# A change to a kernel

A Trainium2 kernel in raw Bass. Each change is traced through the code before it is run; then its result is given, and at the end why.

## The inputs

From the reference program:

~~~python
D_MODEL = 1024
BATCH = 1
SEQ = 1024
DEPTH = 1
DEC_BATCH = 1
DEC_SEQ = 64
PAST_LEN = 512
CHUNK = 64
D_MIX = D_MODEL
D_SSM = D_MIX // 2
D_CONV = D_MIX - D_SSM
SSM_GROUP = 16
N_SSM_GROUPS = D_SSM // SSM_GROUP
SSM_STATE = 64
CONV_WIDTH = 3
CONV_HEADS = 8
D_PROJ = D_SSM + 3 * D_CONV
N_EXPERTS = 64
TOP_K = 6
N_EXPERT_GROUPS = 8
TOPK_GROUPS = 4
D_EXPERT = 256
D_SHARED = D_EXPERT
ROUTED_SCALE = 2.5
MOE_BLOCK = 128
DEEPNORM_ALPHA = (2.0 * DEPTH) ** 0.25
DEEPNORM_BETA = (8.0 * DEPTH) ** -0.25
LN_EPS = 1e-5
RMS_EPS = 1e-6
kernel_name = 'hybrid_s5_shortconv_moe_stream'
~~~

The reference program's inputs, by name, type and shape:

~~~text
x_prompt: float32 [1, 1024, 1024]
x_sample: float32 [1, 64, 1024]
state_ssm_re: float32 [1, 1, 32, 64]
state_ssm_im: float32 [1, 1, 32, 64]
cache_conv: float32 [1, 1, 2, 512]
ln_in_g: float32 [1024]
ln_in_b: float32 [1024]
w_in: float32 [1, 1024, 2048]
lam_re: float32 [1, 32, 64]
lam_im: float32 [1, 32, 64]
log_dt: float32 [1, 32]
ssm_b_re: float32 [1, 32, 64, 16]
ssm_b_im: float32 [1, 32, 64, 16]
ssm_c_re: float32 [1, 32, 16, 64]
ssm_c_im: float32 [1, 32, 16, 64]
ssm_d: float32 [1, 512]
w_glu: float32 [1, 512, 512]
b_glu: float32 [1, 512]
conv_w: float32 [1, 3, 512]
beta_ssm: float32 [1, 512]
beta_conv: float32 [1, 512]
w_out: float32 [1, 1024, 1024]
ln1_g: float32 [1, 1024]
ln1_b: float32 [1, 1024]
w_router: float32 [1, 1024, 64]
router_bias: float32 [1, 64]
w_gate: float32 [1, 64, 1024, 256]
w_up: float32 [1, 64, 1024, 256]
w_down: float32 [1, 64, 256, 1024]
ws_gate: float32 [1, 1024, 256]
ws_up: float32 [1, 1024, 256]
ws_down: float32 [1, 256, 1024]
ln2_g: float32 [1, 1024]
ln2_b: float32 [1, 1024]
~~~

## The kernel

This version passes the check below. Parts that the changes do not touch are left out, as marked.

~~~python
from contextlib import ExitStack
import numpy as np
import concourse.bass as bass
from concourse import mybir
ALU = mybir.AluOpType
ACT = mybir.ActivationFunctionType
F32 = mybir.dt.float32
F32R = mybir.dt.float32r
I32 = mybir.dt.int32
BF16 = mybir.dt.bfloat16
P = 128
D = 1024
KD = D // P
N_PROMPT = 1024
N_SAMPLE = 64
N_TOK = N_PROMPT + N_SAMPLE
N_TILES = (N_TOK + P - 1) // P
LAST_ROWS = N_TOK - (N_TILES - 1) * P
ROWS = N_TILES * P
D_HALF = 512
KH = D_HALF // P
GROUPS = 32
GC = 16
STATE = 64
GT = P // GC
T = 8
NK = N_TOK // T
# ... lines 28 to 31 left out
TOP_K = 6
# ... lines 33 to 44 left out
CW = 384
TOK_CHUNKS = [(0, CW), (CW, CW), (2 * CW, N_TOK - 2 * CW)]
# ... lines 47 to 56 left out
U_WIDE = 3
# ... lines 58 to 67 left out
    def link(ins, sem=own):
        count[sem] = count.get(sem, 0) + 1
        ins.then_inc(sem, 1)
        eng.wait_ge(sem, count[sem])
# ... lines 72 to 82 left out
    def sb(self, name, shape, dt=F32, side=None):
        return self.ctx.enter_context(self.nc.sbuf_tensor(f"{self.stage}_{name}", shape, dt, side=side))
    def ps(self, name, shape, dt=F32):
        return self.ctx.enter_context(self.nc.psum_tensor(f"{self.stage}_{name}", shape, dt))
    def sem(self, name):
        self.sems.append(self.nc.alloc_semaphore(f"{self.stage}_{name}"))
        return self.sems[-1]
# ... lines 90 to 93 left out
def trunk_stage(nc, io, keep, co):
    with ExitStack() as ctx:
# ... lines 96 to 102 left out
        eps = m.sb("eps", [P, 1])
# ... lines 104 to 125 left out
        s_ln, s_par, s_b, s_c = m.sem("ln"), m.sem("par"), m.sem("b"), m.sem("c")
# ... lines 127 to 142 left out
        def _(sp):
# ... lines 144 to 153 left out
            for dst, src in ((lng, io.ln_in_g), (lnb, io.ln_in_b)):
                sp.dma_start(dst[:, :], src.partition_broadcast(P)).then_inc(s_ln, 16)
# ... lines 156 to 188 left out
        def _(act):
# ... lines 190 to 192 left out
            for k, (src, order) in enumerate((
                    (lr, (0, 1)), (li, (0, 1)), (h0, (0, 1)), (h0, (1, 0)))):
                slot = (0, 1, 3, 4)[k]
                for dst, s in dup(rows[:, slot, :], src, order):
                    act.dma_start(dst, s).then_inc(s_par, 16)
            with nc.allow_non_contiguous_dma(reason="a column of step sizes"):
                act.dma_start(ldt[:, :], io.log_dt.rearrange("a g -> g a")).then_inc(s_par, 16)
            def stats_of(i):
# ... lines 201 to 203 left out
                act.activation(neg[:, i:i + 1], sums[:, i:i + 1], ACT.Copy, scale=-1.0 / D).then_inc(s_neg, 1)
# ... lines 205 to 207 left out
            def std(i):
                act.wait_ge(s_square, i + 1)
                act.activation(rs[:, i:i + 1], squares[:, i:i + 1], ACT.Sqrt, bias=eps[:, 0:1],
                               scale=1.0 / D).then_inc(s_std, 1)
# ... lines 212 to 223 left out
            def u_out(n):
                ch, c = u_parts[n]
                lo, ln = TOK_CHUNKS[ch]
                act.wait_ge(s_u, n + 1)
                dst = ut[:, c % U_WIDE, :].rearrange("p (s k) -> p k s", s=T)
                if c >= U_WIDE and ch == 0:
                    act.wait_ge(co.s_uout[c - U_WIDE], 16)
                act.activation(dst[:, lo // T:(lo + ln) // T, :],
                               pu[:, n % 3, 0:ln].rearrange("p (k s) -> p k s", s=T), ACT.Copy).then_inc(s_uact, 1)
# ... lines 233 to 248 left out
            act.activation(co.decay[:, :], t[:, 1, :], ACT.Exp, scale=float(T)).then_inc(s_mag, 1)
# ... lines 250 to 306 left out
        def _(pe):
# ... lines 308 to 317 left out
            def u_part(n):
                ch, c = u_parts[n]
                lo, ln = TOK_CHUNKS[ch]
                pe.wait_ge(co.s_wl, c + 1)
                pe.wait_ge(s_low, min(6 * (ch + 1), 2 * N_TILES))
# ... lines 323 to 326 left out
                for j, (a, b) in enumerate(terms):
                    mm = pe.matmul(pu[:, n % 3, 0:ln], a, b, start=(j == 0), stop=(j == len(terms) - 1))
                mm.then_inc(s_u, 1)
# ... lines 330 to 355 left out
        def _(v):
            link = chain(v, s_v)
            tt, ts, stt = v.tensor_tensor, v.tensor_scalar, v.scalar_tensor_tensor
            def low(i):
                w = P if i < N_TILES - 1 else LAST_ROWS
                for half in range(2):
# ... lines 362 to 364 left out
                    tt(co.hT_l[at], pst[:, n % 3, :, 0:w], co.hT_h[at].bitcast(F32), ALU.subtract).then_inc(s_low, 1)
            def low_w(i):
                v.wait_ge(co.s_wh, i + 1)
                tt(co.win_l[:, i % SPLIT_RING, :, :], co.win[:, i % IN_RING, :, :],
                   co.win_h[:, i % SPLIT_RING, :, :].bitcast(F32), ALU.subtract).then_inc(co.s_wl, 1)
# ... lines 370 to 388 left out
            v.sem_inc(s_rows, 1)
# ... lines 390 to 477 left out
            v.sem_inc(s_bsw, 1)
# ... lines 479 to 488 left out
def mixing_stage(nc, io, keep, co):
    with ExitStack() as ctx:
# ... lines 491 to 516 left out
        sb = m.ps("ssm", [P, 4, 512])
        misc = m.ps("misc", [P, 512])
        s_small, s_const = m.sem("small"), m.sem("const")
# ... lines 520 to 542 left out
        def _(sp):
# ... lines 544 to 555 left out
            with nc.allow_non_contiguous_dma(reason="per-channel rows"):
                sp.dma_start(cacheT[:, :, 0], io.cache_conv[0, 0, 0].rearrange("(c p) -> p c", p=P)).then_inc(s_small, 16)
                sp.dma_start(cacheT[:, :, 1], io.cache_conv[0, 0, 1].rearrange("(c p) -> p c", p=P)).then_inc(s_small, 16)
                for k in range(3):
                    sp.dma_start(taps[:, :, k], io.conv_w[0, k].rearrange("(c p) -> p c", p=P)).then_inc(s_small, 16)
            sp.dma_start(dd[:, :, :], io.ssm_d[0].rearrange("(g c) -> g c", c=GC).partition_broadcast(GC)).then_inc(s_small, 16)
# ... lines 562 to 592 left out
            sp.wait_ge(s_cvout, 16 * 4 * KH)
            sp.wait_ge(s_yout, 16 * T * KH)
            sp.wait_ge(s_ycout, 16 * KH)
        @block.scalar
        def _(act):
# ... lines 598 to 603 left out
            for kind, c in order:
                if kind in column and IN_TILES.index((kind, c)) + 2 < len(IN_TILES):
                    high(IN_TILES.index((kind, c)) + 2)
                if kind in ("v", "gb"):
                    for (lo, ln) in TOK_CHUNKS:
# ... lines 609 to 611 left out
                        if kind == "v":
                            dst = v_sb[:, lo:lo + ln]
                            if c and lo == 0:
                                act.wait_ge(s_cv, c)
                        else:
                            dst = gb[:, lo:lo + ln]
                            if c and lo == 0:
                                act.wait_ge(s_ycout, 16 * c)
                        act.activation(dst, src, ACT.Copy).then_inc(s_pact, 1)
# ... lines 621 to 637 left out
        def _(pool):
# ... lines 639 to 648 left out
            pool.wait_ge(s_small, 16 * 6)
# ... lines 650 to 683 left out
        def _(pe):
            pn = 0
            for kind, c in order:
                if kind in column:
                    i = IN_TILES.index((kind, c))
                    pe.wait_ge(co.s_wl, i + 1)
                    for lo, ln in TOK_CHUNKS:
# ... lines 691 to 694 left out
                        for j, (a, b) in enumerate(terms):
                            mm = pe.matmul(proj[:, pn % 3, 0:ln], a, b, start=(j == 0), stop=(j == len(terms) - 1))
                        mm.then_inc(s_proj, 1)
# ... lines 698 to 706 left out
                if kind == "S":
                    pe.wait_ge(s_c, c + 1)
                    for h in range(2):
                        for q in range(4):
                            gi = 4 * h + q
                            mm = pe.matmul(sb[0:GC, 2 + h, q * P:(q + 1) * P], co.bb[:, GT * c + gi, :],
                                           c1[:, gi, 0:T * GC], start=True, stop=True)
                    mm.then_inc(s_k, 1)
                    pe.wait_ge(s_bt, 6 * (c + 1))
                    pe.wait_ge(s_uin, 16 * T * (c + 1))
                    for j, (g0, gn) in enumerate(TRIPLES):
# ... lines 718 to 725 left out
                        for q in range(gn):
                            mm = pe.matmul(sb[:, b, q * NK:(q + 1) * NK], btsw[:, g0 + q, :], u[:, g0 + q, :],
                                           start=True, stop=True)
                        mm.then_inc(s_bu, 1)
                if kind == "Y":
                    pe.wait_ge(s_toep, 16 * T * (c + 1))
                    pe.wait_ge(s_rot, c + 1)
                    for j, (g0, gn) in enumerate(TRIPLES):
                        for q in range(gn):
# ... lines 735 to 737 left out
                            mm = pe.matmul(o, c2[:, gi, :], hs[:, gi, :], start=False, stop=True)
                        mm.then_inc(s_y, 1)
            pe.wait_ge(s_fin, KH)
            for k in range(2):
                pe.matmul(misc[0:GROUPS, k * P:(k + 1) * P], fin[:, k, 0, :], keep.ident[:, :], start=True, stop=False)
                mm = pe.matmul(misc[0:GROUPS, k * P:(k + 1) * P], fin[:, k, 1, :], swap[:, :], start=False, stop=True)
            mm.then_inc(s_finp, 1)
        @block.vector
        def _(v):
            link = chain(v, s_v)
            tt, ts, stt = v.tensor_tensor, v.tensor_scalar, v.scalar_tensor_tensor
            v.wait_ge(s_small, 16 * 6)
# ... lines 750 to 842 left out
            def low_w(i):
                v.wait_ge(co.s_wh, i + 1)
                tt(co.win_l[:, i % SPLIT_RING, :, :], co.win[:, i % IN_RING, :, :],
                   co.win_h[:, i % SPLIT_RING, :, :].bitcast(F32), ALU.subtract).then_inc(co.s_wl, 1)
            low_w(U_FIRST + 1)
            for kind, c in order:
                if kind in column and IN_TILES.index((kind, c)) + 2 < len(IN_TILES):
                    low_w(IN_TILES.index((kind, c)) + 2)
# ... lines 851 to 861 left out
def output_stage(nc, io, keep, rt):
    with ExitStack() as ctx:
        m = Pools(nc, ctx, "out")
        w = Names()
        w.eps = m.sb("eps", [P, 2])
        w.rr = m.sb("rr", [P, N_TILES, 2])
        with ExitStack() as early:
            a = Pools(nc, early, "out")
            w.out_raw = a.sb("wo_raw", [P, KD, D], F32, "right")
        with ExitStack() as early:
            a = Pools(nc, early, "out")
            w.out_l, w.out_h = (a.sb(n, [P, KD, D], F32R, "right") for n in ("wo_l", "wo_h"))
        rt.raw_up = rt.pool.sb("raw_up", [P, UP_SLOTS, 2, KD, D_EXP], F32, "right")
        rt.raw_dn = rt.pool.sb("raw_dn", [P, DN_SLOTS, 2, D], F32, "right")
        project_stage(nc, io, keep, w, rt)
def project_stage(nc, io, keep, w, rt):
    with ExitStack() as ctx:
        m = Pools(nc, ctx, "proj")
        gT, ycT = keep.gT, keep.ycT
        lng, lnb = rt.raw_dn[:, 0, 0, :], rt.raw_dn[:, 0, 1, :]
        in_h, in_l = m.sb("in_h", [P, 2, KD, P], F32R), m.sb("in_l", [P, 2, KD, P], F32R)
        res = m.sb("res", [P, D])
        x, ax = rt.raw_dn[:, down_slot(0), :, :], rt.raw_dn[:, down_slot(1), :, :]
        w_rt = m.sb("w_rt", [P, KD, N_EXP])
# ... lines 886 to 889 left out
        NE, NG = N_EXP, N_EGRP
# ... lines 891 to 898 left out
        spare = keep.small[:, :]
# ... lines 900 to 902 left out
        bias, base = spare[:, (TOP_K + 4) * NE:(TOP_K + 5) * NE], m.sb("base", [P, NE])
# ... lines 904 to 913 left out
        dst = m.sb("dst", [P, N_TILES, TOP_K], I32)
        eo, jo, over, before = (m.sb(n, [P, 1]) for n in ("eo", "jo", "over", "before"))
        whole, uslot, odd, both, in0, in1 = (m.sb(n, [P, 1]) for n in ("whole", "uslot", "odd", "both", "in0", "in1"))
# ... lines 917 to 919 left out
        with ExitStack() as gate:
            ga = Pools(nc, gate, "glu")
            gn = ga.sb("gn", [P, KH, N_TOK])
# ... lines 923 to 929 stand in the diff
            ra = Pools(nc, raws, "raw")
# ... lines 931 to 948 stand in the diff
        s_tok, s_acc = [m.sem("tok0"), m.sem("tok1")], [m.sem("acc0"), m.sem("acc1")]
        s_inh, s_inl, s_po, s_z, s_zd, s_std, s_neg, s_x = (
            m.sem(n) for n in ("inh", "inl", "po", "z", "zd", "std", "neg", "x"))
# ... lines 952 to 954 left out
        s_bias, s_const = m.sem("bias"), m.sem("const")
        s_mask, s_rank, s_key, s_dst, s_count, s_put = (
            m.sem(n) for n in ("mask", "rank", "key", "dst", "count", "put"))
        s_hot, s_order, s_idx = m.sem("hot"), m.sem("order"), m.sem("idx")
        s_at, s_eo, s_t, s_lists, s_turned = (m.sem(n) for n in ("at", "eo", "t", "lists", "turned"))
# ... lines 960 to 966 stand in the diff
        def added(n):
            return (KH - 1) * (n // KH) + n % KH
        def chunk_of(q):
            return q * P // CW
        def rows_of(q):
            return LAST_ROWS if q == LAST else P
        def tile_of(q):
            return slice(q % N_TILES * P, q % N_TILES * P + rows_of(q))
        @block.sync
        def _(sp):
# ... lines 977 to 985 left out
            def prefetch(e):
                if e >= 2:
                    sp.wait_ge(rt.up_in[e % 2], 32 * (e // 2) + 32 * (e % 2))
                for side, src in enumerate((io.w_gate, io.w_up)):
                    sp.dma_start(rt.raw_up[:, e, side, :, :],
# ... lines 991 to 997 stand in the diff
                sp.dma_start(beta[:, KH:KD], io.beta_conv[0].rearrange("(c p) -> p c", p=P)).then_inc(s_small, 16)
            for k in range(KD):
                sp.dma_start(w.out_raw[:, k, :], io.w_out[0, k * P:(k + 1) * P, :]).then_inc(s_wo[k], 16)
                if k % 2:
                    c = k // 2
                    sp.dma_start(ycT[:, c, 0:N_TOK], io.yc[c * P:(c + 1) * P, :]).then_inc(s_yc[c], 16)
            sp.dma_start(res[:, :], io.resid[0:P, :]).then_inc(s_res, 16)
# ... lines 1005 to 1014 stand in the diff
            for k in range(2):
                sp.dma_start(dn_raw[:, k, :], io.ws_down[0, k * P:(k + 1) * P, :]).then_inc(s_wd, 16)
            for i in range(1, N_TILES):
# ... lines 1018 to 1020 left out
            sp.sem_inc(rt.up_in[1], 32)
            sp.sem_inc(rt.down_in[1], 16)
# ... lines 1023 to 1036 left out
        def _(act):
            def gelu(ch, c):
                lo, ln = TOK_CHUNKS[ch]
                steps = slice(lo // T, (lo + ln) // T)
                act.wait_ge(s_y[c], 16)
                act.activation(gn[:, c, lo:lo + ln].rearrange("p (k s) -> p s k", s=T),
                               gT[:, c, 0:N_TOK].rearrange("p (s k) -> p s k", s=T)[:, :, steps],
                               ACT.Gelu_apprx_tanh).then_inc(s_gelu, 1)
            def sigmoid(n):
                ch, mo = glu[n]
                lo, ln = TOK_CHUNKS[ch]
                act.wait_ge(s_glu, n + 1)
                if n >= 2:
                    act.wait_ge(s_mix, n - 1)
                act.activation(sig[:, n % 2, 0:ln], pl[:, n % 4, 0:ln], ACT.Sigmoid,
                               bias=bglu[:, mo:mo + 1]).then_inc(s_sig, 1)
            def square(n):
                ch, mo = glu[n]
                lo, ln = TOK_CHUNKS[ch]
                act.wait_ge(s_mix, n + 1)
                if n >= 3:
# ... lines 1058 to 1063 stand in the diff
                               scale=beta[:, k:k + 1]).then_inc(s_who, 1)
            def shared_high(j):
                raw, hi, _ = SHARED[j]
                if j < N_UP:
                    act.wait_ge(s_wi, 32)
# ... lines 1069 to 1078 stand in the diff
                    for c in range(KH):
                        act.wait_ge(s_yc[c], 16)
                if N_TILES + 2 > q >= 2:
                    act.wait_ge(s_po, 2 * (q - 1))
                elif q >= N_TILES + 2:
                    act.wait_ge(s_up, q - N_TILES - 1)
                if q >= N_TILES:
                    act.wait_ge(s_xt, 2 * (q - N_TILES + 1))
                n = rows_of(q)
                for part, src in enumerate((gT, ycT)):
# ... lines 1089 to 1096 stand in the diff
                                   ACT.Copy).then_inc(s_xt, 1)
            def normalise(i):
                act.wait_ge(s_zd, i + 1)
                act.activation(rs[:, 0:1], mv[:, 1:2], ACT.Sqrt, bias=w.eps[:, 1:2]).then_inc(s_std, 1)
                act.wait_ge(s_zd, i + 1)
                act.activation(rs[:, 1:2], mv[:, 0:1], ACT.Copy, scale=-1.0).then_inc(s_neg, 1)
# ... lines 1103 to 1133 left out
            act.wait_ge(s_ready, 1)
            for ch, c in passes:
                gelu(ch, c)
            act.wait_ge(s_small, 48)
            for n in range(len(glu)):
                sigmoid(n)
                if n:
                    square(n - 1)
                if n < KD:
# ... lines 1143 to 1153 stand in the diff
                if i >= 2:
                    gate(i - 2)
                in_high(i + 1)
# ... lines 1157 to 1163 stand in the diff
            turned(LAST - 1)
            normalise(LAST)
            silu(0)
# ... lines 1167 to 1185 left out
        def _(pool):
            link = chain(pool, s_pool)
            bound = pool.to_reg(SLOT_ROWS - 1)
            link(pool.memset(ssq[:, :, N_TOK:], 0.0))
            link(pool.memset(ones[:, :], 1.0))
# ... lines 1191 to 1205 stand in the diff
            link(pool.iota(dst[:, 0, :], pattern=[[0, TOP_K]], base=0, channel_multiplier=1))
            link(pool.tensor_copy(row[:, :], dst[:, 0, :]))
            link(pool.memset(sel[:, NE:], BIG))
# ... lines 1209 to 1217 left out
            def put(i):
                pool.wait_ge(s_dst, i + 1)
                for k in range(TOP_K):
# ... lines 1221 to 1229 stand in the diff
            pool.wait_ge(s_put, 16 * TOP_K * N_TILES)
            pool.indirect_dma_start(out=lists.rearrange("p s w -> p (s w)"), out_offset=None,
                                    in_=io.slots.rearrange("(r s) w -> r (s w)", s=P),
# ... lines 1233 to 1245 left out
        def _(pe):
            def split_product(out, a, b, free):
                (ah, al), (bh, bl) = a, b
                terms = [(s[:, k, :], t[:, k, free]) for k in range(ah.shape[1])
                         for s, t in ((ah, bh), (ah, bl), (al, bh))]
# ... lines 1251 to 1272 stand in the diff
            def project(i, h):
                n = 2 * i + h
                pe.wait_ge(s_inl, i + 1)
                if n == 0:
                    pe.wait_ge(s_wlo, KD)
                if n < 2:
                    pe.wait_ge(s_sig, len(glu) - 2 + 2 * n)
                if n >= 2:
                    pe.wait_ge(s_z, n - 1)
                for part in range(2):
                    ks = slice(KH * part, KH * (part + 1))
                    mm = split_product(po[:, n % 2, part, :], (in_h[:, i % 2, ks, :], in_l[:, i % 2, ks, :]),
                                       (w.out_h[:, ks, :], w.out_l[:, ks, :]), slice(512 * h, 512 * (h + 1)))
                mm.then_inc(s_po, 1)
            def turn_x(i):
                pe.wait_ge(s_x, i + 1)
                for h in range(2):
                    if i:
                        pe.wait_ge(s_xt, 2 * (i - 1) + h + 1)
                    for k in range(4):
                        tr = pe.transpose(pt[:, h, k * P:(k + 1) * P], x[:, i % 2, (4 * h + k) * P:(4 * h + k + 1) * P],
                                          keep.ident[:, :])
                    tr.then_inc(s_tr, 1)
            def route(i):
# ... lines 1297 to 1301 left out
                for k in range(KD):
                    src = (gT, ycT)[k // KH]
                    mm = pe.matmul(pm[:, 0:NE], src[:, k % KH, i * P:(i + 1) * P], w_rt[:, k, :], start=(k == 0),
                                   stop=(k == KD - 1))
                mm.then_inc(s_rl, 1)
# ... lines 1307 to 1313 stand in the diff
                mm = pe.matmul(pg[:, 0:NE], upper[:, :], mask_b[:, i, :], start=True, stop=(i == 0))
                for j in range(i):
                    mm = pe.matmul(pg[:, 0:NE], ones_b[:, :], mask_b[:, j, :], start=False, stop=(j == i - 1))
                mm.then_inc(s_rank, 1)
            def count():
                pe.wait_ge(s_mask, N_TILES)
                pe.wait_ge(s_xt, 2 * N_TILES)
                for j in range(N_TILES):
                    mm = pe.matmul(pt[:, 0, 0:NE], ones_b[:, :], mask_b[:, j, :], start=(j == 0),
                                   stop=(j == N_TILES - 1))
                mm.then_inc(s_count, 1)
            def up(j):
                q = N_TILES + j
                pe.wait_ge(s_inl, q + 1)
                if j == 0:
                    pe.wait_ge(s_wls, N_UP)
# ... lines 1330 to 1333 left out
                split_product(po[:, 0, j % 2, :], (in_h[:, q % 2, :, :], in_l[:, q % 2, :, :]), (w.in_h, w.in_l),
                              slice(0, 2 * D_EXP)).then_inc(s_up, 1)
            def turn_hid(j):
# ... lines 1337 to 1341 left out
                for k in range(2):
                    tr = pe.transpose(pm[:, 128 + k * P:128 + (k + 1) * P], hid[:, k * P:(k + 1) * P], keep.ident[:, :])
                tr.then_inc(s_ht, 1)
            def down(j):
# ... lines 1346 to 1348 left out
                else:
                    pe.wait_ge(s_z, 2 * N_TILES)
                    pe.wait_ge(s_wls, len(SHARED))
                for h in range(2):
                    mm = split_product(po[:, 1, h, :], (hid_h, hid_l), (w.dn_h, w.dn_l), slice(512 * h, 512 * (h + 1)))
                mm.then_inc(s_pd, 1)
# ... lines 1355 to 1358 left out
            def turn_tables():
                pe.wait_ge(s_eo, 1)
                for k, col in enumerate((in0, in1, uslot, dslot)):
                    tr = pe.transpose(pt[0:1, 0, k * P:(k + 1) * P], col[:, 0:1], keep.ident[:, :])
                tr.then_inc(s_t, 1)
            def turn_lists():
                pe.wait_ge(s_lists, 16)
# ... lines 1366 to 1383 stand in the diff
            rank(LAST - 6)
            route(LAST - 1)
            turn_hid(0)
# ... lines 1387 to 1407 left out
        def _(v):
            link = chain(v, s_v)
            tt, ts, stt = v.tensor_tensor, v.tensor_scalar, v.scalar_tensor_tensor
            def in_low(q):
                n = rows_of(q)
                for part, src in enumerate((gT, ycT)):
                    ks = slice(KH * part, KH * (part + 1))
                    v.wait_ge(s_inh, 2 * q + part + 1)
                    low = tt(in_l[:, q % 2, ks, 0:n], src[:, :, tile_of(q)], in_h[:, q % 2, ks, 0:n].bitcast(F32),
                             ALU.subtract)
                low.then_inc(s_inl, 1)
            def total(i, h):
                n = 2 * i + h
                cols = slice(512 * h, 512 * (h + 1))
# ... lines 1422 to 1429 left out
                link(stt(out=z, in0=po[:, n % 2, 0, :], scalar=w.rr[:, i, 0:1], in1=res[:, cols],
                         op0=ALU.mult, op1=ALU.add))
                link(stt(out=z, in0=po[:, n % 2, 1, :], scalar=w.rr[:, i, 1:2], in1=z, op0=ALU.mult, op1=ALU.add), s_z)
# ... lines 1433 to 1435 left out
            def norm(i):
                v.wait_ge(s_std, i + 1)
                v.wait_ge(s_neg, i + 1)
                link(v.reciprocal(rs[:, 0:1], rs[:, 0:1]))
# ... lines 1440 to 1445 left out
            def choose_groups(i):
# ... lines 1447 to 1450 left out
                link(tt(sel[:, 0:NE], sc[:, i % 2, :], bias, ALU.add))
# ... lines 1452 to 1462 left out
            def choose_experts(i):
# ... lines 1464 to 1469 left out
                v.sem_inc(s_mask, 1)
# ... lines 1471 to 1474 left out
                link(v.reciprocal(wsum[:, :], wsum[:, :]))
# ... lines 1476 to 1491 left out
            def hid_low(j):
                v.wait_ge(s_hh, j + 1)
                tt(hid_l[:, :, :], pm[:, 128:384].rearrange("p (k t) -> p k t", k=2), hid_h[:, :, :].bitcast(F32),
                   ALU.subtract).then_inc(s_hl, 1)
            def spread(kind, k):
# ... lines 1497 to 1499 left out
                link(v.reciprocal(many[:, k:k + 1], many[:, k:k + 1]))
                link(ts(same, same, 0.5, many[:, k:k + 1], ALU.subtract, ALU.mult))
                link(tt(kind, kind, same, ALU.mult))
            def diagonal(out, values):
                link(tt(cmp[0:NE, :], values[0:NE, :], keep.ident[0:NE, 0:NE], ALU.mult))
                link(v.reduce_sum(out[0:NE, :], cmp[0:NE, :], axis=mybir.AxisListType.X))
            def order_experts():
# ... lines 1507 to 1510 left out
                link(ts(nblk, nblk, ROUND, None, ALU.subtract))
# ... lines 1512 to 1530 left out
            def block_rows():
# ... lines 1532 to 1539 left out
                link(tt(jo[:, :], row[:, 0:1], before[:, :], ALU.subtract))
# ... lines 1541 to 1549 left out
            def block_counts():
                for slot, n in ((uslot, UP_SLOTS), (dslot, DN_SLOTS), (odd, 2)):
                    link(ts(whole[:, :], eo[:, :], 1.0 / n, 0.5 / n - 0.5, ALU.mult, ALU.add))
                    link(ts(whole[:, :], whole[:, :], ROUND, None, ALU.add))
                    link(ts(whole[:, :], whole[:, :], ROUND, None, ALU.subtract))
# ... lines 1555 to 1568 left out
            def mixed(n):
                ch, mo = glu[n]
                lo, ln = TOK_CHUNKS[ch]
                v.wait_ge(s_sig, n + 1)
                tt(gT[:, mo, lo:lo + ln], gn[:, mo, lo:lo + ln], sig[:, n % 2, 0:ln], ALU.mult).then_inc(s_mix, 1)
            def add_square(n):
                ch, mo = glu[n]
                lo, ln = TOK_CHUNKS[ch]
                v.wait_ge(s_sq, n + 1)
                if mo:
                    if n >= 2:
                        v.wait_ge(s_added, added(n - 1))
                    tt(ssq[:, 0, lo:lo + ln], ssq[:, 0, lo:lo + ln], sq[:, n % 2, 0:ln], ALU.add).then_inc(s_added, 1)
            def out_low(k):
# ... lines 1583 to 1590 stand in the diff
                    add_square(n - 1)
                if n < KD:
# ... lines 1593 to 1601 stand in the diff
                if i >= 3:
# ... lines 1603 to 1612 stand in the diff
            choose_experts(LAST - 2)
            in_low(LAST + 2)
            norm(LAST)
            hidden(0)
# ... lines 1617 to 1658 left out
def expert_stage(nc, io, keep, rt):
    with ExitStack() as ctx:
        m = Pools(nc, ctx, "moe")
        raw_up, raw_dn = rt.raw_up, rt.raw_dn
        up_h, up_l = m.sb("up_h", [P, 2, 2, KD, D_EXP], F32R), m.sb("up_l", [P, 2, 2, KD, D_EXP], F32R)
        idx_g, idx_s = m.sb("idx_g", [P, 2], I32), m.sb("idx_s", [P, 2], I32)
        xg = m.sb("xg", [P, 2, D])
        x_h, x_l = m.sb("x_h", [P, 2, KD, P], F32R), m.sb("x_l", [P, 2, KD, P], F32R)
# ... lines 1667 to 1672 left out
        eps, warm = m.sb("eps", [P, 1]), m.sb("warm", [P, 1])
# ... lines 1674 to 1689 left out
        s_lng, s_lnb, s_eps, s_sum, s_mean, s_square, s_neg, s_std, s_y, s_out, s_v = (
            m.sem(n) for n in ("lng", "lnb", "eps", "sum", "mean", "square", "neg", "std", "y", "out", "vch"))
# ... lines 1692 to 1697 left out
        total = [piece(t) for t in range(N_TILES)]
        lng, lnb = piece(12), piece(13)
        y_tail = [first_acc[N_TILES - 1], total[N_TILES - 1]]
# ... lines 1701 to 1731 left out
        def _(sp):
            def gate_up(e, slot, odd, until):
                expert = entry(sp, ORDER, e, N_EXP - 1)
                wait(sp, up_l_done, until)
                sp.sem_inc(sp_go, 1)
                wait(sp, up_in[odd], e * 16 + 16 * odd)
                sp.sem_inc(sp_go, 1)
# ... lines 1739 to 1741 left out
            def down(e, slot, odd, until):
                expert = entry(sp, ORDER, e, N_EXP - 1)
                wait(sp, dn_l_done, until)
                sp.sem_inc(sp_go, 1)
                wait(sp, down_in[odd], e * 8 + 8 * odd)
                sp.sem_inc(sp_go, 1)
# ... lines 1748 to 1773 left out
            sp.sem_inc(sp_go, 1)
# ... lines 1775 to 1777 left out
            sp.sem_inc(sp_go, 1)
# ... lines 1779 to 1784 left out
            sp.sem_inc(sp_go, 1)
            for i in range(N_TILES):
                sp.dma_start(total[i], io.acc[1][i * P:(i + 1) * P, :]).then_inc(s_x[i], 16)
                if EARLY <= i + EARLY - 1 < N_TILES:
                    load_first(i + EARLY - 1)
            for i in range(N_TILES):
                sp.wait_ge(s_y, i + 1)
                if i < N_TILES - 1:
                    sp.dma_start(io.out_y_p[0, i * P:(i + 1) * P, :], total[i]).then_inc(s_out, 16)
                else:
                    sp.dma_start(io.out_y_s[0], total[i][0:LAST_ROWS, :]).then_inc(s_out, 16)
            sp.wait_ge(s_out, 16 * N_TILES)
        @block.scalar
        def _(act):
# ... lines 1799 to 1806 left out
            def up_high_first(n, par, entries):
# ... lines 1808 to 1810 left out
                act.sem_inc(act_go, 1)
                wait(act, up_in[1], in1 * 2)
                act.sem_inc(act_go, 1)
# ... lines 1814 to 1838 left out
            def down_high(n, par, entries):
# ... lines 1840 to 1842 left out
                act.sem_inc(act_go, 1)
                wait(act, down_in[1], in1)
                act.sem_inc(act_go, 1)
                act.activation(dn_h[:, :, :], raw_dn[:, bass.ds(slot, 1), :, :].rearrange("p a k n -> p (a k) n"),
                               ACT.Copy).then_inc(dn_h_done, 1)
            def tail_high(n, k):
# ... lines 1849 to 1851 left out
                act.sem_inc(act_go, 1)
                wait(act, down_in[1], in1)
                act.sem_inc(act_go, 1)
# ... lines 1855 to 1896 left out
            act.sem_inc(act_go, 1)
            y_tail_out(second, 0, p_tr[:, :, :])
            y_tail_out(last, 1, p_dn[:, :, :])
            for i in range(N_TILES):
                act.wait_ge(s_sum, i + 1)
                act.activation(first_acc[i], total[i], ACT.Identity, accum_out=sums[:, i:i + 1]).then_inc(s_mean, 1)
                act.wait_ge(s_mean, i + 1)
                act.activation(neg[:, i:i + 1], sums[:, i:i + 1], ACT.Copy, scale=-1.0 / D).then_inc(s_neg, 1)
# ... lines 1905 to 1908 left out
                act.activation(rs[:, i:i + 1], squares[:, i:i + 1], ACT.Sqrt, bias=eps[:, 0:1],
                               scale=1.0 / D).then_inc(s_std, 1)
        @block.gpsimd
        def _(pool):
            bound = pool.to_reg(N_TOK - 1)
            def gather(n, par):
# ... lines 1915 to 1918 left out
                pool.sem_inc(go, 1)
# ... lines 1920 to 1922 left out
            def scatter(n, par):
# ... lines 1924 to 1926 left out
                pool.sem_inc(go, 1)
# ... lines 1928 to 1931 left out
            def scatter_tail(n, par, k, src):
                wait(pool, y_act, n + 1)
                pool.sem_inc(go, 1)
                wait(pool, added[par], dma_count(n - 2, par))
                pool.sem_inc(go, 1)
# ... lines 1937 to 1950 left out
            pool.memset(eps[:, :], LN_EPS).then_inc(s_eps, 1)
# ... lines 1952 to 1963 left out
        def _(pe):
            def up(n, par):
# ... lines 1966 to 1970 left out
                for i, (x, w) in enumerate(terms):
                    mm = pe.matmul(p_gu[:, par, :].rearrange("p (a n) -> p a n", a=2), x, w, start=(i == 0), stop=(i == len(terms) - 1))
                mm.then_inc(up_done, 1)
            def down(n, par):
# ... lines 1975 to 1977 left out
                for h in range(2):
# ... lines 1979 to 1981 left out
                    for i, (a, w) in enumerate(terms):
                        mm = pe.matmul(p_dn[:, h, :], a, w, start=(i == 0), stop=(i == len(terms) - 1))
                mm.then_inc(down_done, 1)
# ... lines 1985 to 2013 left out
            def down_tail(n, par, k, out):
                pe.wait_ge(tail_l_done, k + 1)
                wait(pe, hidl_done, n + 1)
                for h in range(2):
# ... lines 2018 to 2020 left out
                    for i, (a, w) in enumerate(terms):
                        mm = pe.matmul(out[:, h, :], a, w, start=(i == 0), stop=(i == len(terms) - 1))
                mm.then_inc(down_done, 1)
# ... lines 2024 to 2035 left out
        def _(v):
# ... lines 2037 to 2055 left out
            def hid_low(n, par):
                wait(v, hidh_done, n + 1)
                wait(v, down_done, n)
                tt(hid_l[:, :, :], p_ht[:, 0:2 * P].rearrange("p (k t) -> p k t", k=2),
                   hid_h[:, :, :].bitcast(F32), ALU.subtract).then_inc(hidl_done, 1)
            def hid_tail_low(n, k):
                wait(v, hidh_done, n + 1)
                tt(hid_split(x_l, k), p_ht[:, 0:2 * P].rearrange("p (k t) -> p k t", k=2),
                   hid_split(x_h, k).bitcast(F32), ALU.subtract).then_inc(hidl_done, 1)
            def down_low(n, par, slot):
                wait(v, dn_h_done, n + 1)
                tt(dn_l[:, :, :], raw_dn[:, bass.ds(slot, 1), :, :].rearrange("p a k n -> p (a k) n"),
                   dn_h[:, :, :].bitcast(F32), ALU.subtract).then_inc(dn_l_done, 1)
# ... lines 2069 to 2084 left out
            def tail_low(n, k):
                slot = entry(v, DOWN, n, DN_SLOTS - 1)
                v.wait_ge(tail_h_done, k + 1)
                tt(tail_split(up_l, k), raw_dn[:, bass.ds(slot, 1), :, :].rearrange("p a k n -> p (a k) n"),
                   tail_split(up_h, k).bitcast(F32), ALU.subtract).then_inc(tail_l_done, 1)
# ... lines 2090 to 2109 left out
            for i in range(N_TILES + 2):
                if i < N_TILES:
                    v.wait_ge(s_x[i], 32)
                    tt(total[i], total[i], first_acc[i], ALU.add).then_inc(s_sum, 1)
                if i >= 2:
                    affine(i - 2)
def build(nc, args):
    io = Names()
    io.x_prompt, io.x_sample, io.state_ssm_re = args["x_prompt"], args["x_sample"], args["state_ssm_re"]
    io.state_ssm_im, io.cache_conv, io.ln_in_g = args["state_ssm_im"], args["cache_conv"], args["ln_in_g"]
    io.ln_in_b, io.w_in, io.lam_re = args["ln_in_b"], args["w_in"], args["lam_re"]
    io.lam_im, io.log_dt, io.ssm_b_re = args["lam_im"], args["log_dt"], args["ssm_b_re"]
    io.ssm_b_im, io.ssm_c_re, io.ssm_c_im = args["ssm_b_im"], args["ssm_c_re"], args["ssm_c_im"]
    io.ssm_d, io.w_glu, io.b_glu = args["ssm_d"], args["w_glu"], args["b_glu"]
    io.conv_w, io.beta_ssm, io.beta_conv = args["conv_w"], args["beta_ssm"], args["beta_conv"]
    io.w_out, io.ln1_g, io.ln1_b = args["w_out"], args["ln1_g"], args["ln1_b"]
    io.w_router, io.router_bias, io.w_gate = args["w_router"], args["router_bias"], args["w_gate"]
    io.w_up, io.w_down, io.ws_gate = args["w_up"], args["w_down"], args["ws_gate"]
    io.ws_up, io.ws_down, io.ln2_g = args["ws_up"], args["ws_down"], args["ln2_g"]
    io.ln2_b, io.out_y_p, io.out_y_s = args["ln2_b"], args["out_y_p"], args["out_y_s"]
    io.out_ssm_re_p, io.out_ssm_im_p, io.out_conv_p = args["out_ssm_re_p"], args["out_ssm_im_p"], args["out_conv_p"]
    io.out_ssm_re_s, io.out_ssm_im_s, io.out_conv_s = args["out_ssm_re_s"], args["out_ssm_im_s"], args["out_conv_s"]
    def dram(name, shape):
        return nc.dram_tensor(name, shape, F32, kind="Internal").ap()
    io.resid = dram("resid", (ROWS, D))
    io.ud = dram("ud", (D_HALF, N_TOK))
    io.yd = dram("yd", (D_HALF, N_TOK))
    io.yc = dram("yc", (D_HALF, N_TOK))
    io.slots = dram("slots", (SLOT_ROWS, 2))
    io.tok = dram("tok", (ROWS, D))
    io.acc = [dram("acc0", (ROWS, D)), dram("acc1", (ROWS, D))]
    with ExitStack() as ctx:
        m = Pools(nc, ctx, "keep")
        keep = Names()
        keep.ident = m.sb("ident", [P, P])
        keep.small = m.sb("small", [P, 8 * P])
        with ExitStack() as moe:
# ... lines 2147 to 2155 left out
            with ExitStack() as first:
# ... lines 2157 to 2177 left out
                co.s_uout = [f.sem(f"uout{c}") for c in range(KH)]
# ... lines 2179 to 2206 left out
        args[name] = nc.dram_tensor(f"{name}_dram", shape, _mybir.dt.from_np(_np.dtype("float32")),
                                    kind="ExternalOutput").ap()
# ... lines 2209 to 2211 left out
~~~

## The check

Each version is built for the chip and then run in the instruction-level simulator with its race detector on. The run must end, and the outputs must be finite and agree with the reference within bounds. A version can fail by a data race, a semaphore race, a deadlock, NaN or inf, wrong values, a read of memory that it has not written, or a refusal by the build. The simulator fills memory that was never written with NaN and refuses most reads of bytes that still belong to an earlier tile.

## Change 1, to the kernel above

~~~diff
--- before.py
+++ after.py
@@ -923,7 +923,7 @@
             w_glu = ga.sb("w_glu", [P, KH, D_HALF])
             bglu = ga.sb("bglu", [P, KH])
             beta = ga.sb("beta", [P, KD])
-            sig, sq = ga.sb("sig", [P, 2, CW]), ga.sb("sq", [P, 2, CW])
+            sig, sq, sqy = (ga.sb(n, [P, 2, CW]) for n in ("sig", "sq", "sqy"))
             ssq = ga.sb("ssq", [P, 2, ROWS])
             ones = ga.sb("ones", [P, 1])
         with ExitStack() as raws:
@@ -931,18 +931,18 @@
             in_raw, dn_raw = ra.sb("wi", [P, KD, 2 * D_EXP]), ra.sb("wd", [P, 2, D])
         w.in_l, w.dn_l = m.sb("wi_l", [P, KD, 2 * D_EXP], F32R), m.sb("wd_l", [P, 2, D], F32R)
         w.in_h, w.dn_h = m.sb("wi_h", [P, KD, 2 * D_EXP], F32R), m.sb("wd_h", [P, 2, D], F32R)
-        sqt = keep.small[:, 0:CW]
         po = m.ps("po", [P, 2, 2, 512])
         pt = m.ps("pt", [P, 2, 512])
         pg = m.ps("pg", [P, 512])
         pm = m.ps("pm", [P, 512])
         pl = po[:, :, :, :].rearrange("p a b n -> p (a b) n")
-        s_wg, s_small, s_ready = m.sem("wg"), m.sem("small"), m.sem("ready")
+        s_wg = [m.sem(f"wg{k}") for k in range(KH)]
+        s_small, s_ready = m.sem("small"), m.sem("ready")
         s_y, s_yc = [m.sem(f"y{c}") for c in range(KH)], [m.sem(f"yc{c}") for c in range(KH)]
         s_wo = [m.sem(f"wo{k}") for k in range(KD)]
         s_wi, s_wd = m.sem("wi"), m.sem("wd")
         s_gelu, s_glu, s_sig, s_mix, s_sq, s_added = (m.sem(n) for n in ("gelu", "glu", "sig", "mix", "sq", "added"))
-        s_ysq, s_ss, s_rt = m.sem("ysq"), m.sem("ss"), m.sem("rt")
+        s_ysq, s_yadd, s_ss, s_rt = m.sem("ysq"), m.sem("yadd"), m.sem("ss"), m.sem("rt")
         s_who, s_wlo, s_whs, s_wls = (m.sem(n) for n in ("who", "wlo", "whs", "wls"))
         s_ln, s_v, s_pool = m.sem("ln"), m.sem("vch"), m.sem("poolch")
         s_res, s_alpha, s_ax = (m.sem(n) for n in ("res", "alpha", "ax"))
@@ -960,7 +960,11 @@
         block = ctx.enter_context(nc.Block())
         LAST = N_TILES - 1
         glu = [(ch, mo) for ch in range(len(TOK_CHUNKS)) for mo in range(KH)]
-        passes = [(ch, c) for c in range(KH) for ch in (0, 1)] + [(2, c) for c in range(KH)]
+        N_CH = len(TOK_CHUNKS)
+        passes = [(ch, c) for c in range(KH) for ch in range(N_CH)]
+        y_parts = [(c, lo, ln) for c in range(KH) for lo, ln in TOK_CHUNKS]
+        SUMS = 3
+        groups = [slice(N_TILES // SUMS * g, N_TILES // SUMS * (g + 1)) for g in range(SUMS)]
         SHARED = [tuple(t[:, 2 * k:2 * k + 2, :] for t in (in_raw, w.in_h, w.in_l)) for k in range(KD // 2)]
         SHARED += [tuple(t[:, k, :] for t in (dn_raw, w.dn_h, w.dn_l)) for k in range(2)]
         N_UP = KD // 2
@@ -991,7 +995,7 @@
                                  src[0, e].rearrange("(p k) n -> p k n", p=P)).then_inc(rt.up_in[e % 2], 16)
             for c in range(KH):
                 sp.dma_start(gT[:, c, 0:N_TOK], io.yd[c * P:(c + 1) * P, :]).then_inc(s_y[c], 16)
-            sp.dma_start(w_glu[:, :, :], io.w_glu[0].rearrange("(k p) n -> p k n", p=P)).then_inc(s_wg, 16)
+                sp.dma_start(w_glu[:, c, :], io.w_glu[0, c * P:(c + 1) * P, :]).then_inc(s_wg[c], 16)
             with nc.allow_non_contiguous_dma(reason="per-channel rows"):
                 sp.dma_start(bglu[:, :], io.b_glu[0].rearrange("(c p) -> p c", p=P)).then_inc(s_small, 16)
                 sp.dma_start(beta[:, 0:KH], io.beta_ssm[0].rearrange("(c p) -> p c", p=P)).then_inc(s_small, 16)
@@ -1005,10 +1009,9 @@
             sp.dma_start(lng[:, :], io.ln1_g[0].partition_broadcast(P)).then_inc(s_ln, 16)
             sp.dma_start(lnb[:, :], io.ln1_b[0].partition_broadcast(P)).then_inc(s_ln, 16)
             sp.dma_start(w_rt[:, :, :], io.w_router[0].rearrange("(k p) n -> p k n", p=P)).then_inc(s_wr, 16)
-            sp.wait_ge(s_ysq, 1)
             sp.dma_start(bias, io.router_bias[0].partition_broadcast(P)).then_inc(s_bias, 16)
             sp.wait_ge(s_wlo, KD)
-            sp.wait_ge(s_ss, 1)
+            sp.wait_ge(s_ss, SUMS)
             for half, src in enumerate((io.ws_gate, io.ws_up)):
                 sp.dma_start(in_raw[:, :, D_EXP * half:D_EXP * (half + 1)],
                              src[0].rearrange("(k p) n -> p k n", p=P)).then_inc(s_wi, 16)
@@ -1058,6 +1061,13 @@
                     act.wait_ge(s_added, added(n - 2))
                 dst = ssq[:, 0, lo:lo + ln] if mo == 0 else sq[:, n % 2, 0:ln]
                 act.activation(dst, gT[:, mo, lo:lo + ln], ACT.Square).then_inc(s_sq, 1)
+            def square_y(n):
+                c, lo, ln = y_parts[n]
+                act.wait_ge(s_yc[c], 16)
+                if n >= N_CH + 2:
+                    act.wait_ge(s_yadd, n - N_CH - 1)
+                dst = sqy[:, n % 2, 0:ln] if c else ssq[:, 1, lo:lo + ln]
+                act.activation(dst, ycT[:, c, lo:lo + ln], ACT.Square).then_inc(s_ysq, 1)
             def out_high(k):
                 act.wait_ge(s_wo[k], 16)
                 act.activation(w.out_h[:, k, :], w.out_raw[:, k, :], ACT.Copy,
@@ -1069,10 +1079,10 @@
                 else:
                     act.wait_ge(s_wd, 32)
                 act.activation(hi, raw, ACT.Copy).then_inc(s_whs, 1)
-            def row_scales():
-                act.wait_ge(s_ss, 1)
-                act.activation(w.rr[:, :, :].rearrange("p a b -> p (a b)"), pg[:, 0:2 * N_TILES], ACT.Sqrt,
-                               bias=w.eps[:, 0:1], scale=1.0 / D_HALF).then_inc(s_rt, 1)
+            def row_scales(g):
+                act.wait_ge(s_ss, g + 1)
+                act.activation(w.rr[:, groups[g], :], pg[:, 0:2 * N_TILES].rearrange("p (a b) -> p a b", b=2)[:, groups[g], :],
+                               ACT.Sqrt, bias=w.eps[:, 0:1], scale=1.0 / D_HALF).then_inc(s_rt, 1)
             def in_high(q):
                 if q < N_TILES:
                     act.wait_ge(s_mix, KH * (chunk_of(q) + 1))
@@ -1089,8 +1099,6 @@
                     act.activation(in_h[:, q % 2, KH * part:KH * (part + 1), 0:n], src[:, :, tile_of(q)],
                                    ACT.Copy).then_inc(s_inh, 1)
             def turned(i):
-                if i == 0:
-                    act.wait_ge(s_ysq, 1)
                 for h, dst_t in enumerate((gT, ycT)):
                     act.wait_ge(s_tr, 2 * i + h + 1)
                     act.activation(dst_t[:, :, i * P:(i + 1) * P], pt[:, h, :].rearrange("p (k t) -> p k t", k=4),
@@ -1143,11 +1151,18 @@
                     out_high(n)
                 if n == KD:
                     in_high(0)
+                if n >= KD:
+                    square_y(2 * n - len(glu))
+                    square_y(2 * n - len(glu) + 1)
+                elif n >= KH:
+                    square_y(n - KH)
             square(len(glu) - 1)
             residual(0)
             for i in range(N_TILES):
                 if i >= 2:
                     turned(i - 2)
+                if 1 <= i < SUMS:
+                    row_scales(i)
                 if i:
                     normalise(i - 1)
                     residual(i)
@@ -1157,7 +1172,7 @@
                 if i:
                     scaled(i - 1)
                 else:
-                    row_scales()
+                    row_scales(0)
                 if 2 <= i < 2 + len(SHARED):
                     shared_high(i - 2)
             in_high(LAST + 2)
@@ -1191,15 +1206,6 @@
             link(pool.memset(w.eps[:, 0:1], RMS_EPS))
             link(pool.memset(w.eps[:, 1:2], LN_EPS))
             pool.sem_inc(s_ready, 1)
-            for c in range(KH):
-                pool.wait_ge(s_yc[c], 16)
-                for lo, ln in TOK_CHUNKS:
-                    total = ssq[:, 1, lo:lo + ln]
-                    y = ycT[:, c, lo:lo + ln]
-                    link(pool.tensor_tensor(sqt[:, 0:ln] if c else total, y, y, ALU.mult))
-                    if c:
-                        link(pool.tensor_tensor(total, total, sqt[:, 0:ln], ALU.add))
-            pool.sem_inc(s_ysq, 1)
             link(pool.memset(ones_b[:, :], 1.0))
             link(pool.affine_select(out=upper[:, :], in_=ones_b[:, :], compare_op=ALU.is_gt, fill=0.0, base=0,
                                     pattern=[[1, P]], channel_multiplier=-1))
@@ -1221,9 +1227,6 @@
                     pool.indirect_dma_start(out=io.slots, in_=pay[:, i, k, :], in_offset=None,
                                             out_offset=bass.IndirectOffsetOnAxis(ap=dst[:, i, k:k + 1], axis=0),
                                             bounds_check=bound, oob_is_err=False).then_inc(s_put, 16)
-            for j, (raw, hi, lo) in enumerate(SHARED):
-                pool.wait_ge(s_whs, j + 1)
-                pool.tensor_tensor(lo, raw, hi.bitcast(F32), ALU.subtract).then_inc(s_wls, 1)
             for i in range(N_TILES):
                 put(i)
             pool.wait_ge(s_at, 1)
@@ -1251,22 +1254,31 @@
                 for i, (s, t) in enumerate(terms):
                     mm = pe.matmul(out, s, t, start=(i == 0), stop=(i == len(terms) - 1))
                 return mm
+            def gate_products_first():
+                lo, ln = TOK_CHUNKS[0]
+                for k in range(KH):
+                    pe.wait_ge(s_wg[k], 16)
+                    pe.wait_ge(s_gelu, passes.index((0, k)) + 1)
+                    for mo in range(KH):
+                        mm = pe.matmul(pl[:, mo, 0:ln], w_glu[:, k, mo * P:(mo + 1) * P], gn[:, k, lo:lo + ln],
+                                       start=(k == 0), stop=(k == KH - 1))
+                        if k == KH - 1:
+                            mm.then_inc(s_glu, 1)
             def gate_product(n):
                 ch, mo = glu[n]
                 lo, ln = TOK_CHUNKS[ch]
-                if n >= 4:
-                    pe.wait_ge(s_sig, n - 3)
+                pe.wait_ge(s_sig, n - 3)
                 for k in range(KH):
                     if mo == 0:
                         pe.wait_ge(s_gelu, passes.index((ch, k)) + 1)
                     mm = pe.matmul(pl[:, n % 4, 0:ln], w_glu[:, k, mo * P:(mo + 1) * P], gn[:, k, lo:lo + ln],
                                    start=(k == 0), stop=(k == KH - 1))
                 mm.then_inc(s_glu, 1)
-            def square_sums():
-                pe.wait_ge(s_ysq, 1)
+            def square_sums(g):
+                pe.wait_ge(s_yadd, len(y_parts) - N_CH)
                 pe.wait_ge(s_added, added(len(glu) - 1))
                 for part in range(2):
-                    for i in range(N_TILES):
+                    for i in range(N_TILES)[groups[g]]:
                         mm = pe.matmul(pg[:, 2 * i + part:2 * i + part + 1], ssq[:, part, i * P:(i + 1) * P], ones[:, :],
                                        start=True, stop=True)
                 mm.then_inc(s_ss, 1)
@@ -1307,7 +1319,7 @@
             def rank(i):
                 if i == 0:
                     pe.wait_ge(s_const, 1)
-                    pe.wait_ge(s_rt, 1)
+                    pe.wait_ge(s_rt, SUMS)
                 else:
                     pe.wait_ge(s_key, i)
                 pe.wait_ge(s_mask, i + 1)
@@ -1366,18 +1378,22 @@
                 for k in range(2):
                     tr = pe.transpose(pt[:, 1, k * P:(k + 1) * P], lists[:, :, k], keep.ident[:, :])
                 tr.then_inc(s_turned, 1)
-            pe.wait_ge(s_wg, 16)
-            for n in range(len(glu)):
+            gate_products_first()
+            for n in range(KH, len(glu)):
                 gate_product(n)
             for i in range(N_TILES):
                 project(i, 0)
                 if i == 0:
-                    square_sums()
+                    square_sums(0)
+                if i == 1:
+                    square_sums(2)
                 if i >= 2:
                     route(i - 2)
                 if i >= 7:
                     rank(i - 7)
                 project(i, 1)
+                if i == 0:
+                    square_sums(1)
                 if i:
                     turn_x(i - 1)
             up(0)
@@ -1583,8 +1599,21 @@
                 v.wait_ge(s_who, k + 1)
                 stt(out=w.out_l[:, k, :], in0=w.out_raw[:, k, :], scalar=beta[:, k:k + 1],
                     in1=w.out_h[:, k, :].bitcast(F32), op0=ALU.mult, op1=ALU.subtract).then_inc(s_wlo, 1)
+            def add_square_y(n):
+                c, lo, ln = y_parts[n]
+                v.wait_ge(s_ysq, n + 1)
+                if c:
+                    if n >= 2 * N_CH:
+                        v.wait_ge(s_yadd, n - 2 * N_CH + 1)
+                    tt(ssq[:, 1, lo:lo + ln], ssq[:, 1, lo:lo + ln], sqy[:, n % 2, 0:ln], ALU.add).then_inc(s_yadd, 1)
+            def shared_low(j):
+                raw, hi, lo = SHARED[j]
+                v.wait_ge(s_whs, j + 1)
+                tt(lo, raw, hi.bitcast(F32), ALU.subtract).then_inc(s_wls, 1)
+            def scale_rows(g):
+                v.wait_ge(s_rt, g + 1)
+                link(v.reciprocal(w.rr[:, groups[g], :], w.rr[:, groups[g], :]))
             v.wait_ge(s_ready, 1)
-            v.wait_ge(s_gelu, len(passes))
             for n in range(len(glu)):
                 mixed(n)
                 if n:
@@ -1593,9 +1622,13 @@
                     out_low(n)
                 if n == KD:
                     in_low(0)
+                if n >= KD:
+                    add_square_y(2 * n - len(glu))
+                    add_square_y(2 * n - len(glu) + 1)
+                elif n >= KH:
+                    add_square_y(n - KH)
             add_square(len(glu) - 1)
-            v.wait_ge(s_rt, 1)
-            link(v.reciprocal(w.rr[:, :, :], w.rr[:, :, :]))
+            scale_rows(0)
             for i in range(N_TILES):
                 if i:
                     total(i - 1, 1)
@@ -1603,10 +1636,14 @@
                     choose_experts(i - 3)
                 if i:
                     norm(i - 1)
+                if 1 <= i < SUMS:
+                    scale_rows(i)
                 total(i, 0)
                 in_low(i + 1)
                 if i >= 2:
                     choose_groups(i - 2)
+                if 3 <= i < 3 + len(SHARED):
+                    shared_low(i - 3)
                 if i >= 7:
                     place(i - 7)
             total(LAST, 1)
~~~

### Trace

**Step 1. The hunks.**
- SBUF: `sqy` [P,2,384] joins the gate region, and `sqt` in `keep.small` goes.
- Semaphores: `s_wg` becomes four and `s_yadd` is new.
- `passes` is reordered. `y_parts` (12), `SUMS` = 3 and `groups` are added.
- sp: `w_glu` loads in four slices. The `s_ysq` wait before `bias` goes, and `s_ss` is awaited at 3.
- act: `square_y` is added, `row_scales(g)` reads part of `pg`, and `turned` loses its `s_ysq` wait.
- pool: the squares of y and the shared low parts go.
- pe: `gate_products_first`, `square_sums(g)` in three places, and `rank(0)` waits `s_rt` at 3.
- v: `add_square_y`, `shared_low` and `scale_rows(g)` are added, and the `s_gelu` wait goes.

**Step 2. Space.** The gate tensors now take gn 17408, w_glu 8192, bglu 16, beta 32, three rings 9216, ssq 9216 and ones 4, which is 44084 bytes. Later owners of that range are `in_l`, `dn_l`, `in_h` and `dn_h`, 49152 bytes, over raws of 24576. The old gate sum was 41012. Both are below 49152, so the peak does not grow even with padding.

**Step 3. Can the shared weights land on live gate data?** sp waits `s_wlo` 8 and `s_ss` 3. The third sum follows `s_yadd` 9 and `s_added` 9 on PE, so `sqy`, `sq`, `sig`, `gn` and `bglu` have had their last readers, and PE itself has read `ssq` and `ones`. `beta` is last read by `out_low`, hence `s_wlo`. `shared_high` writes `in_h` only after `s_wi` 32. No live bytes are hit.

**Step 4. w_glu and the first products.** Slice c is rows c*128 on, the same as the old rearrange. PE waits every `s_wg[k]` once. `passes.index((0,k))+1` is 1, 4, 7, 10, and the ACT engine runs all gelus before any wait on PE. Four groups are open together, but `pl[:, mo, 0:ln]` places each in its own 2 KiB bank, so the `start=(k == 0)` of one clears no other. `s_glu` reaches 4. `gate_product(4)` waits `s_sig` 1, the reader of bank 0; `gate_product(11)` waits 8, the reader of bank 3.

**Step 5. The dropped `s_gelu` wait on v.** Does `mixed(3)` overwrite gT column 3 while gelu 11 or 12 (chunks 1 and 2 of c = 3) still reads it? PE has only awaited 10. `mixed(3)` waits `s_sig` 4, whose sigmoids follow all twelve gelus on ACT, a strict FIFO by the Trainium skill's account of the engine queues. The increment is attached to the later activation, so those reads are behind it. `gn` for `mixed(0)` comes from gelu 1, awaited through PE; for `mixed(4)` the value awaited is up to 11. The s_small wait is unchanged.

**Step 6. The y ring.** `square_y` runs at n = 4..7 as parts 0..3, then at n = 8, 9, 10, 11 as (4,5), (6,7), (8,9), (10,11). Parts 0..2 write `ssq[:, 1]`. Part 5 reuses slot 1, read by add 3, which makes `s_yadd` 1, and 5-3-1 = 1. Part 11 waits 7, made by add 9, the same slot. On v, part 3 reads the ACT result of part 0 under `s_ysq` 4. Part 6 waits `s_yadd` 1 (add 3), and part 11 waits 6 (add 8, the same chunk). The final count is 9 = 12-3, what `square_sums` awaits. Counts are exact.

**Step 7. Can ACT and v lock in that loop?** ACT at n = 8 needs add 3, which v makes at n = 7 from `s_ysq` 4, issued at ACT n = 7. ACT at n = 9 needs adds 4 and 5 from v n = 8, which need sigmoid 8, `in_high(0)` and `s_ysq` 6, all from ACT n = 8. ACT at n = 11 needs adds 8 and 9 from v n = 10, fed by ACT n = 10. The yc loads on sp wait on nothing printed. No cycle.

**Step 8. Rows scales, progress.** `groups` are tiles 0-2, 3-5, 6-8, columns 6g..6g+5 of `pg`; source and destination are both [P,3,2]. v calls `scale_rows(0)` before the loop, 1 at i = 1, 2 at i = 2, ahead of `total(3, 0)` and `total(6, 0)`. At i = 1 ACT reaches `row_scales(1)` before `normalise(0)`; it needs `s_ss` 2, issued after `project(0, 1)`, which needs `s_inl` 1 and sigmoids only. At i = 2 `row_scales(2)` follows `turned(0)`, and `turn_x(0)` follows `square_sums(2)` on PE. `project(1, 0)` needs `s_inl` 2 and `s_z` 1, from v at i = 0. All advance.

**Step 9. One bank, two engines.** `square_sums(1)` writes `pg` columns 6-11 while `row_scales(0)` may read 0-5. Which wait separates them? `project(0, 1)` awaits `s_inl` 1 and `s_sig` 12, neither `s_rt`. Nothing printed orders them. Bytes are disjoint, but the Trainium skill's PSUM page calls simultaneous access to one bank and quadrant a collision, whatever the columns. In time, 24 matmuls of 512 columns stand between `square_sums(0)` and `square_sums(1)`, against one six-column read that ACT makes after `in_high(1)`. For `square_sums(2)`, `s_z` 1 implies `row_scales(0)` finished; `row_scales(1)` is next on ACT in the printed order, with 24 more matmuls of `project(1, 0)` before the write. The overlap is possible on paper and unlikely in the schedule. `rank(0)` overwrites columns 0-63 only after `s_rt` 3.

**Step 10. Shared low parts on v.** i = 3..8 gives j = 0..5, all six. `s_whs` j+1 comes from ACT at i = 2..7, which itself waited `s_wi` or `s_wd`. Low and raw share addresses element for element, so the subtraction is in place. `up(0)` waits 4 and `down` 6, after the loop. Operands are SBUF on v, which is legal.

**Step 11. Removed waits.** `turned` rewrites ycT; its former pool reader is gone, and the new reader `square_y` is proved complete by `s_yadd` 9, which precedes `s_ss` and so the `s_tr` chain. `bias` occupies 640-703 of `keep.small`; `sqt` was 0-383. Other `spare` users are partly in lines left out. Pool's `s_ready` precedes all uses of `ones` and the `ssq` tail through v.

**Step 12. Weighing.** Counts, slots and lifetimes close. The riskiest new access is the `pg` bank shared by `square_sums(g+1)` and `row_scales(g)`: disjoint columns, separated by a whole `project`, yet by no wait. The gT overwrite closes on `v.wait_ge(s_sig, n + 1)`. The forecast is a pass, with a bank conflict as the main alternative.

Verdict before the run: it passes the check (chance of passing: 66 in 100).

### Result

The version failed with a data race.

~~~text
PsumBankConflict: PSUM bank conflict (core 0): PE WRITE(proj_pg) and the earlier Activation READ(proj_pg) both use PSUM bank 6, partitions 0-31, and nothing orders them: the earlier instruction is Activation instruction #219 and engine PE is only synchronized with Activation instructions through #215.
Prior Instruction I-3602 : ACT Activation wait:S[proj_ss]>=1 out=[dt.float32@out_rr_set:[[18, 128], [1, 6]]] in=[dt.float32@proj_pg_set:[[512, 128], [1, 6]], dt.float32@out_eps_set:[[2, 128], [1, 1]], 0.001953125, 0] func=ActivationFunctionType.Sqrt  update:S[proj_rt]++1
Current Instruction I-4184 :  PE Matmult wait:S[proj_added]>=9 out=[dt.float32@proj_pg_set+6:[[512, 128], [1, 1]]] in=[dt.float32@glu_ones_set:[[1, 128], [1, 1]], dt.float32@glu_ssq_set+384:[[2304, 128], [1, 128]]] start_tensor_calc=True stop_tensor_calc=True tile_size=(128, 128) tile_position=(0, 0) 
~~~

## Trying a fix

Step 9 found this fault: PE's write I-4184 at `proj_pg_set+6` is `square_sums(1)`, and Activation's read I-3602, #219, is `row_scales(0)`, while PE is synchronized only through #215. The repair must make each later `square_sums(g)` await `s_rt` at g.

~~~diff
--- before.py
+++ after.py
@@ -1277,4 +1277,6 @@
             def square_sums(g):
                 pe.wait_ge(s_yadd, len(y_parts) - N_CH)
+                if g:
+                    pe.wait_ge(s_rt, g)
                 pe.wait_ge(s_added, added(len(glu) - 1))
                 for part in range(2):
~~~

PE now starts group 1 after `row_scales(0)` and group 2 after `row_scales(1)`, so no write to `pg` is unordered with an earlier read. The new risk is deadlock: `row_scales(0)` needs `in_high(1)` and `s_ss` 1, neither later on PE; `row_scales(1)` opens the next ACT iteration and needs `s_ss` 2. Both are reached before the waits that depend on them. A later fault, perhaps around the shared weights, could still be hidden. Chance of passing: 88 in 100.

The patched version passed the check.

The pass confirms that both later groups are now ordered, with no deadlock; the patched version was not run on a chip. The argument against deadlock passes over `residual(0)`, which stands before `row_scales(0)` on ACT and whose lines are left out; for that part only the run speaks. The patch cures the fault and keeps the split into three groups. "The repair must make each later `square_sums(g)` await `s_rt`" is too strong: a wait on the increment attached to a later activation that follows that read on ACT would order them too.

## Why change 1 failed

The Trainium skill's PSUM page decides it: simultaneous accesses by two engines to one bank and quadrant collide, disjoint columns included. Before the change, one `square_sums()` was read by one `row_scales()`, and `rank(0)` waited `pe.wait_ge(s_rt, 1)` before reusing the bank. On a chip, an overlap could return wrong row scales and end with status 1004; how often was not run.

The trace in hindsight. Step 9 wrote "Nothing printed orders them" and then closed the pair with "possible on paper and unlikely in the schedule". It took 24 matmuls of distance for separation. The check runs a race detector, which asks for an ordering and not for an overlap in time.

Distance bounds nothing here either, since ACT reaches `row_scales(0)` only after `in_high(1)` and its own waits. Step 9 leaned on matmul counts again for `row_scales(1)` against `square_sums(2)`. The patched version orders that pair as well, because g = 2 waits for `s_rt` 2.

Step 12 repeated "yet by no wait" and still forecast a pass. Step 8 was right that everything advances, but progress shows no exclusion. The 44084 and 49152 bytes of step 2, the nine increments of `s_yadd` in step 6 and the 24 matmuls of step 9 hold on recount.

To carry over. When one PSUM pass is split so that one engine writes the next group into a bank and quadrant whose previous group another engine reads, look for an order, by one wait or a chain of waits, from that reader's completion to each later write; a different bank or quadrant would also keep the two apart. Disjoint columns and a long run of matmuls in between do not replace it.
